# A change to a kernel

A Trainium2 kernel in raw Bass. Each change is traced through the code before it is run; then its result is given, and at the end why.

## The inputs

From the reference program:

~~~python
D_MODEL = 1024
BATCH = 1
SEQ = 256
DEPTH = 2
EPS = 1e-6
CHUNK = 128
RET_HEADS = 4
RET_DK = 256
RET_DV = 512
RET_QK = RET_HEADS * RET_DK
RET_V = RET_HEADS * RET_DV
ROPE_BASE = 10000.0
SSD_INNER = 2 * D_MODEL
SSD_HEADDIM = 64
SSD_HEADS = SSD_INNER // SSD_HEADDIM
SSD_GROUPS = 4
SSD_HPG = SSD_HEADS // SSD_GROUPS
SSD_STATE = 128
SSD_CONV = 4
SSD_BC = SSD_GROUPS * SSD_STATE
SSD_CONV_CH = SSD_INNER + 2 * SSD_BC
D_FF = -(-8 * D_MODEL // (3 * 256)) * 256
IN_SIZES = (RET_QK, RET_QK, RET_V, RET_V, SSD_INNER, SSD_CONV_CH, SSD_HEADS, D_MODEL, D_MODEL)
D_IN = sum(IN_SIZES)
GRID_W = 64
CTX_LEN = 256
N_HEADS = 8
Q_LORA = 256
KV_LORA = 128
QK_NOPE = 64
QK_ROPE = 32
V_HEAD = 64
ATT_WIDTH = N_HEADS * V_HEAD
ATT_SCALE = (QK_NOPE + QK_ROPE) ** -0.5
Q_BLOCK = 128
FOURIER_WIDTH = 256
POOL_WINDOWS = (2, 4, 8, 16)
POOL_GROUP = 64
POOL_WIDTH = POOL_GROUP * len(POOL_WINDOWS)
N_BRANCH = 3
PEER_HEADS = 8
N_KEYS = 128
N_EXPERTS = N_KEYS * N_KEYS
def setup_inputs(seed=0):
    out = dict(first_inputs(seed))
    for name, value in second_inputs(seed + 1).items():
        if name != "x":
            out[name + "_2"] = value
    return out
def setup_inputs(seed=0):
    import zlib
    import numpy as np
    out = dict(_drawn_inputs(seed))
    spreads = {}
    factors = {'d_skip': 4.579,
     'ssd_norm_w': 3.056,
     'ctx_2': 3.904,
     'b_mod_2': 3.782,
     'norm1_g_2': 6.611,
     'norm2_g_2': 35.968,
     'b_gate_2': 8.0,
     'q_norm_g_2': 8.0,
     'kv_norm_g_2': 8.0,
     'pool_scale_2': 8.0,
     'final_g_2': 8.335}
    for name, (base, spread) in spreads.items():
        noise = np.random.default_rng([zlib.crc32(name.encode()), seed]).standard_normal(out[name].shape)
        drawn = base * np.exp(spread * noise) if base else spread * noise
        out[name] = __import__('jax').numpy.asarray(drawn.astype(out[name].dtype))
    for name, factor in factors.items():
        out[name] = (out[name] * factor).astype(out[name].dtype)
    return out
~~~

## The kernel

This version passes the check below. Parts that the changes do not touch are left out, as marked.

~~~python
from contextlib import ExitStack
import concourse.bass as bass
from concourse import mybir
import numpy as np
P = 128
EPS = 1e-6
F32 = mybir.dt.float32
U32 = mybir.dt.uint32
ALU = mybir.AluOpType
ACT = mybir.ActivationFunctionType
AX = mybir.AxisListType
COLS = [("nmix", 8), ("nffn", 8), ("snw", 16), ("cw", 96), ("cb", 24),
# ... lines 13 to 17 left out
class Queue:
    def __init__(self, eng, sem):
        self.eng, self.sem, self.count, self.seen = eng, sem, 0, {}
    def wait(self, *tokens):
        for sem, value in tokens:
            if self.seen.get(sem.name, 0) < value:
                self.eng.wait_ge(sem, value)
                self.seen[sem.name] = value
    def __call__(self, issue, *tokens):
        self.wait(*tokens)
        issue(self.eng).then_inc(self.sem, 1)
        self.count += 1
        return (self.sem, self.count)
    def quiet(self, issue, *tokens):
        self.wait(*tokens)
        issue(self.eng)
    @property
    def last(self):
        return (self.sem, self.count)
class Lane:
    def __init__(self, sem):
        self.sem, self.count = sem, 0
    def start(self, q, issue, *tokens):
        q.wait(*tokens)
        issue(q.eng).then_inc(self.sem, 16)
        self.count += 16
        return (self.sem, self.count)
class Slot:
    def __init__(self, ap, lane=None):
        self.ap, self.lane, self.free, self.full = ap, lane, (), ()
class Ring:
    def __init__(self, slots):
        self.slots, self.at = slots, 0
    def take(self):
        s = self.slots[self.at % len(self.slots)]
        self.at += 1
        return s
class Arena:
    def __init__(self, base, start, size):
        self.base, self.start, self.size, self.at = base, start, size, 0
    def get(self, n, shape=None, parts=P):
        assert self.at + n <= self.size, (self.at, n, self.size)
        o = self.start + self.at
        self.at += n
        ap = self.base[0:parts, o:o + n]
        if shape is not None and len(shape) == 2:
            ap = ap.rearrange("p (a b) -> p a b", a=shape[0])
        elif shape is not None and len(shape) == 3:
# ... lines 66 to 77 stand in the diff
            return ctx.enter_context(nc.semaphore(name))
        PE = Queue(nc.tensor, sem("s_pe"))
        V = Queue(nc.vector, sem("s_v"))
        S = Queue(nc.scalar, sem("s_s"))
        G = Queue(nc.gpsimd, sem("s_g"))
        SP = Queue(nc.sync, sem("s_sp"))
        lane_c = Lane(sem("d_c"))
        lane_st = Lane(sem("d_st"))
        mods = nc.dram_tensor("mods", [2, 2, 6, 1024], F32, kind="Internal").ap()
        whole = Arena(big, 0, BIG_N)
        ident = whole.get(128)
        umask = whole.get(128)
        ones = whole.get(128)
        pmat = whole.get(96, parts=96)
        cols = whole.get(2 * NCOL, (2, NCOL))
        rows = whole.get(192, (2, 96))
        X = whole.get(2048, (2, 1024))
        C = whole.get(2048, (2, 1024))
        KC = whole.get(2048, (8, 256), parts=96)
        VC = whole.get(1024, (2, 512))
# ... lines 98 to 104 stand in the diff
        for l in range(2):
            o = 0
            for name, n in COLS:
# ... lines 108 to 115 left out
        consts = [
            (ident, t["ident"]), (umask, t["umask"]), (pmat, t["pmat"]),
            (cols.rearrange("p a b -> p (a b)"), t["cols"]),
            (rows.rearrange("p a b -> p (a b)"), t["rows"].to_broadcast([P, 192])),
            (X, t["x"].rearrange("a (t p) d -> p (a t) d", p=P)),
            (C, t["ctx"].rearrange("a (t p) d -> p (a t) d", p=P)),
        ]
        for dst, src in consts:
            cst = lane_c.start(SP, lambda e: e.dma_start(dst, src))
# ... lines 125 to 129 left out
                prep.append(V(lambda e: e.tensor_scalar(a, a, 0.5, None, ALU.mult), cst))
        ready = [cst, ones_ok, prep[-1]]
        for q in (PE, V, S, G):
# ... lines 133 to 145 stand in the diff
        def mm_end(o, lhsT, rhs, start, stop, *tokens):
            return PE(lambda e: e.matmul(o, lhsT, rhs, start=start, stop=stop), *tokens)
        def group(o, pairs, *tokens):
            n = len(pairs)
            for i, (a, b) in enumerate(pairs):
                f = mm_end if i == n - 1 else mm
                r = f(o, a, b, i == 0, i == n - 1, *tokens)
            return r
        def by_token(env, w, wt, hT, hT_ok, n=256, off=0):
            ps = env.psums.take()
            o = ps.ap[:, 0:2 * n].rearrange("p (t n) -> p t n", t=2)
            for tt in range(2):
                done = group(o[:, tt, :], [(hT[:, k, tt * P:tt * P + P], wt[:, k, off:off + n])
                                           for k in range(hT.shape[1])], w.full, *hT_ok, *ps.free)
            return ps, o, done
        def by_channel(env, w, wt, hT, hT_ok, m=2, off=0):
            ps = env.psums.take()
# ... lines 163 to 167 left out
        def bc(ap, n):
            return ap.unsqueeze(2).to_broadcast([ap.shape[0], ap.shape[1], n])
# ... lines 170 to 177 left out
        G.wait(half)
        def sumsq(sm, src, dump, i, *tokens):
            return S(lambda e: e.activation(dump, src, ACT.Square, accum_out=sm[:, i:i + 1]), *tokens)
        def transposed(env, blocks, dst, src_ok, dst_free, scale=None, eng=None):
# ... lines 182 to 192 left out
            elif eng is V:
                r = V(lambda e: e.tensor_copy(dst, o), done, *dst_free)
            else:
                r = S(lambda e: e.copy(dst, o), done, *dst_free)
            ps.free = (r,)
            return r
        def first_block(env, env2):
            ar = Arena(big, A0, A_SIZE)
            hT = ar.get(2048, (8, 256))
            wslots = [Slot(ar.get(2048), Lane(sem(f"wa{i}"))) for i in range(3)]
            env.wring = Ring(wslots)
            tok1 = Ring([Slot(ar.get(1024, (2, 512))) for _ in range(2)])
            tok2 = Ring([Slot(ar.get(1024, (2, 512))) for _ in range(2)])
            area = ar.get(6144, (24, 256))
            qk = area[:, 16:24, :]
            MT = ar.get(2048, (8, 256))
            cv = Ring([Slot(ar.get(512, (2, 256))) for _ in range(2)])
# ... lines 210 to 220 stand in the diff
            ca = lc.start(SP, lambda e: e.dma_start(rope.rearrange("p a b -> p (a b)"), t["rope"]))
            for q in (V, S):
                q.wait(ca)
            sm = small
            def norm_to_hT(scale_cols, x_ok, free):
                for tt in range(2):
                    ss = sumsq(sm, X[:, tt, :], hn[:, tt, :], tt, *x_ok, *free)
                r = rstd(sm, (ss,), 2, 1.0 / 1024, EPS)
                for tt in range(2):
                    h = V(lambda e: e.tensor_scalar(hn[:, tt, :], X[:, tt, :], sm[:, 8 + tt:9 + tt], None,
                                                    ALU.mult), r, ss)
                    for g in range(2):
                        ok = transposed(env2, [hn[:, tt, (4 * g + i) * P:(4 * g + i + 1) * P] for i in range(4)],
                                        hT[:, 4 * g:4 * g + 4, tt * P:(tt + 1) * P], (h,), free,
                                        scale=scale_cols[:, 4 * g:4 * g + 4])
                return ok
            for l in range(2):
                free = join()
# ... lines 239 to 242 left out
                    w = weights(env, t["w1"][l, nblk[0]], 2048)
                    nblk[0] += 1
                    return w, w.ap.rearrange("p (k n) -> p k n", k=8)
# ... lines 246 to 253 stand in the diff
                a = S(lambda e: e.activation(D[1], D[1], ACT.Exp), a)
                ea = S(lambda e: e.activation(D[5][:, 0:32], row[l, "alog"], ACT.Exp))
                a = V(lambda e: e.tensor_scalar(D[2], D[1], 2.0, None, ALU.add), a)
                a = V(lambda e: e.reciprocal(D[2], D[2]), a)
                a = V(lambda e: e.tensor_tensor(D[2], D[1], D[2], ALU.mult), a)
                a = V(lambda e: e.tensor_tensor(D[1], D[2], D[2], ALU.mult), a)
                a = V(lambda e: e.tensor_scalar(D[3], D[1], 1.0 / 17, 1.0 / 15, ALU.mult, ALU.add), a)
                for n in (13, 11, 9, 7, 5, 3, 1):
                    a = V(lambda e: e.tensor_tensor(D[3], D[3], D[1], ALU.mult), a)
                    a = V(lambda e: e.tensor_scalar(D[3], D[3], 1.0 / n, None, ALU.add), a)
                a = V(lambda e: e.scalar_tensor_tensor(D[3], D[3], 2.0, D[2], ALU.mult, ALU.mult), a)
                a = V(lambda e: e.scalar_tensor_tensor(D[4], D[0], 0.0, D[3], ALU.max, ALU.add), a)
                a = V(lambda e: e.scalar_tensor_tensor(d32[6], d32[4], -1.0, bcm(D[5][:, 0:32], 2),
                                                       ALU.mult, ALU.mult), a, ea)
                la = d32[6]
                la_ok = a
                ps = env2.psums.take()
# ... lines 271 to 314 left out
                for g in range(4):
# ... lines 316 to 381 left out
                    for tt in range(2):
# ... lines 383 to 389 left out
                        ss = sumsq(sm, zt, xt, tt, a)
# ... lines 391 to 400 left out
                def merge(first, y_ok):
                    for i in range(4):
# ... lines 403 to 406 left out
                        s_ok = S(lambda e: e.activation(s.ap, o, ACT.Tanh, scale=0.5), done, *s.free)
# ... lines 408 to 436 left out
                for h in range(4):
# ... lines 438 to 471 left out
                    Q, K = half[:, 0:2, :], half[:, 2:4, :]
# ... lines 473 to 481 left out
                    s_ok = V(lambda e: e.tensor_tensor(s2[:, 256:384], ps.ap[:, 256:384], rmask[:, h, 0:128],
# ... lines 483 to 489 left out
                    for tt, dd in ((0, d0), (1, d1)):
                        ss = sumsq(sm, yp[tt].ap[:, :], vs.ap[:, tt, :], tt, dd, d1)
# ... lines 492 to 504 left out
                for i in range(4):
# ... lines 506 to 509 left out
                    x_ok = V(lambda e: e.scalar_tensor_tensor(xc, o, 0.5, xc, ALU.mult, ALU.add), done)
# ... lines 511 to 529 left out
                for i in range(11):
                    w = weights(env, t["wd"][l, i], 2048)
                    wk = w.ap.rearrange("p (k n) -> p k n", k=2)
                    for k in range(2):
                        for tt in range(2):
                            for n in range(2):
                                ps = pss[2 * tt + n]
                                kk = 2 * i + k
# ... lines 538 to 542 left out
                for tt in range(2):
                    for n in range(2):
                        ps = pss[2 * tt + n]
                        xc = X[:, tt, 512 * n:512 * n + 512]
                        x_ok = V(lambda e: e.scalar_tensor_tensor(xc, ps.ap[:, :], 0.5, xc, ALU.mult, ALU.add), done)
                        ps.free = (x_ok,)
                yield
            free = join()
            fl = Lane(sem("d_fn"))
            fw = MT.rearrange("p a b -> p (a b)")[:, 0:1024]
            f_ok = fl.start(SP, lambda e: e.dma_start(fw, t["fnorm"][0].to_broadcast([P, 1024])), *free)
            full_norm(sm, X, hn, fw, f_ok)
        def full_norm(sm, X, dump, fw, f_ok):
            for tt in range(2):
                ss = sumsq(sm, X[:, tt, :], dump[:, tt, :], tt, V.last)
            r = rstd(sm, (ss,), 2, 1.0 / 1024, EPS)
            for tt in range(2):
                a = V(lambda e: e.scalar_tensor_tensor(X[:, tt, :], X[:, tt, :], sm[:, 8 + tt:9 + tt], fw,
                                                       ALU.mult, ALU.mult), r, f_ok)
            return a
        def modulation(env, ar):
            c2 = ar.get(16)
            c3 = ar.get(16)
# ... lines 566 to 579 stand in the diff
                        w = weights(env, t["wmod"][l, 4 * v + i], 2048)
                        wk = w.ap.rearrange("p (k n) -> p k n", k=8)
                        ps = env.psums.take()
                        done = group(ps.ap[0:2, 0:256], [(cc[:, k, :], wk[:, k, :]) for k in range(8)],
                                     w.full, a, *ps.free)
                        w.free = (done,)
                        o = 1024 * v + 256 * i
# ... lines 587 to 609 stand in the diff
                a = V(lambda e: e.scalar_tensor_tensor(h[:, tt, :], X[:, tt, :], sm[:, 8 + tt:9 + tt], sc,
                                                       ALU.mult, ALU.mult), r, g1)
                a = V(lambda e: e.tensor_tensor(h[:, tt, :], h[:, tt, :], sh, ALU.add), a)
                for g in range(2):
                    ok = transposed(env, [h[:, tt, (4 * g + i) * P:(4 * g + i + 1) * P] for i in range(4)],
                                    hT[:, 4 * g:4 * g + 4, tt * P:(tt + 1) * P], (a,), ())
                yield
            env.hT_ok = (ok,)
        def low_rank(env, sm, w, hT, hT_ok, n, off, wt, tmp, dst, gcols):
            ps, o, done = by_token(env, w, wt, hT, hT_ok, n=n, off=off)
            for tt in range(2):
                ss = sumsq(sm, o[:, tt, :], tmp[:, tt, :], tt, done)
            r = rstd(sm, (ss,), 2, 1.0 / n, EPS)
            for tt in range(2):
                a = V(lambda e: e.tensor_scalar(tmp[:, tt, :], o[:, tt, :], sm[:, 8 + tt:9 + tt], None, ALU.mult),
                      r, ss)
# ... lines 626 to 637 left out
        def keys_values(env, sm, ar, l, hT, K, Vv, cs):
            ckn = ar.get(256, (2, 128))
            ckvT = ar.get(256, (1, 256))
            rt = ar.get(512, (2, 256), parts=96) if cs is not None else None
            w = weights(env, t["wkv"][l], 8 * 160)
            wt = w.ap[:, 0:1280].rearrange("p (k n) -> p k n", k=8)
            ok = low_rank(env, sm, w, hT, env.hT_ok, P, 0, wt, ckn, ckvT, col[l, "kvg"])
            ps = env.psums.take()
            done = group(ps.ap[64:96, 0:256], [(wt[:, k, 128:160], hT[:, k, :]) for k in range(8)], *ps.free)
            w.free = (done,)
            if cs is None:
                r = S(lambda e: e.copy(K[64:96, :, :], bcm(ps.ap[64:96, 0:256], 8)), done)
                ps.free = (r,)
            else:
                z = V(lambda e: e.memset(rt[:, 0, :], 0.0))
                a = V(lambda e: e.tensor_copy(rt[64:96, 0, :], ps.ap[64:96, 0:256]), done, z)
                ps.free = (a,)
                a = rotated(env, rt[:, 0:1, :], 1, a, cs, rt[:, 1:2, :])
                r = S(lambda e: e.copy(K[64:96, :, :], bcm(rt[64:96, 0, :], 8)), a)
            yield
            w = weights(env, t["wukv"][l], 1024)
            for h in range(0, 8, 2):
                ps = env.psums.take()
                o = ps.ap[0:64, :].rearrange("p (n t) -> p n t", n=2)
                for i in range(2):
                    done = mm_end(o[:, i, :], w.ap[:, 64 * (h + i):64 * (h + i) + 64], ckvT[:, 0, :], True, True,
                                  w.full, ok, *ps.free)
                r2 = S(lambda e: e.copy(K[0:64, h:h + 2, :], o), done)
                ps.free = (r2,)
            for tt in range(2):
                ps = env.psums.take()
                done = mm_end(ps.ap[:, :], ckvT[:, 0, tt * P:tt * P + P], w.ap[:, 512:1024], True, True, *ps.free)
                r3 = V(lambda e: e.tensor_copy(Vv[:, tt, :], ps.ap[:, :]), done)
                ps.free = (r3,)
            w.free = (done,)
            yield
            env.kv_ok = (r, r2, r3)
        def mixer(env, sm, ar, l, hT, X, vec, rope_on):
# ... lines 676 to 682 stand in the diff
                Vv = ar.get(1024, (2, 512))
            else:
                K, Vv = KC, VC
            attT = ar.get(1024, (4, 256))
            mark = ar.at
            yield from keys_values(env, sm, ar, l, hT, K, Vv, cs)
# ... lines 689 to 692 left out
            prs = Ring([Slot(ar.get(512)) for _ in range(2)])
            pts = Ring([Slot(ar.get(512, (4, 128))) for _ in range(2)])
            rt = cqn.rearrange("p a b -> p (a b)")[0:96, :].rearrange("p (a b) -> p a b", a=2)
            w = weights(env, t["wcq"][l], 2048)
            ok = low_rank(env, sm, w, hT, env.hT_ok, 256, 0, w.ap.rearrange("p (k n) -> p k n", k=8),
                          cqn, cqT, col[l, "qg"])
            w.free = (PE.last,)
# ... lines 700 to 715 left out
            for tt in range(2):
                for h in range(8):
# ... lines 718 to 723 left out
                    sc = ps.ap[:, 0:nk * P]
# ... lines 725 to 729 left out
                    e_ok = S(lambda e: e.activation(pr, sc, ACT.Exp, bias=sm[:, c + 1:c + 2], scale=ATT_SCALE,
                                                    accum_out=sm[:, c + 2:c + 3]), a, *p.free)
                    ps.free = (e_ok,)
                    rc = V(lambda e: e.reciprocal(sm[:, c + 3:c + 4], sm[:, c + 2:c + 3]), e_ok)
# ... lines 734 to 736 left out
                    p.free = (PE.last,)
                    ps = env.psums.take()
                    vals = [VC[:, 0, :], VC[:, 1, :]] + ([Vv[:, 0, :], Vv[:, 1, :]] if rope_on else [])
                    done = group(ps.ap[:, 0:64], [(pt.ap[:, i, :], vals[i][:, 64 * h:64 * h + 64])
                                                  for i in range(nk)], pt_ok, *ps.free)
                    pt.free = (done,)
                    at_ok = V(lambda e: e.tensor_scalar(att[:, tt, 64 * h:64 * h + 64], ps.ap[:, 0:64],
                                                        sm[:, c + 3:c + 4], None, ALU.mult), done, rc)
                    ps.free = (at_ok,)
# ... lines 746 to 752 stand in the diff
            fT = ar.get(512, (2, 256))
            zp = ar.get(512, (2, 256))
            poT = ar.get(512, (2, 256))
            pyT = ar.get(512, (2, 256))
            sg = [ar.get(512, (2, 256)) for _ in range(3)]
            ty = ar.get(512, (2, 256))
            MT = ar.get(2048, (8, 256))
            m2 = ar.get(1024)
            hT_ok = env.hT_ok
            w = weights(env, t["wzf"][l], 2048)
            ps, o, done = by_channel(env, w, w.ap.rearrange("p (k n) -> p k n", k=8), hT, hT_ok)
            w.free = (done,)
            z_ok = S(lambda e: e.copy(zfT, o), done)
# ... lines 766 to 810 left out
            for c in range(4):
                s_ok = []
                for b in range(3):
# ... lines 814 to 816 left out
                    for m in range(2):
                        n = 8 * b + 2 * c + m
                        k = S(lambda e: e.activation(sg[b][:, m, :], o[:, m, :], ACT.Tanh, scale=0.5,
                                                     bias=col[l, "bg"][:, n:n + 1]), done, V.last)
                    ps.free = (k,)
                    s_ok.append(k)
# ... lines 823 to 825 left out
                for b, (src, k0, n, ok) in enumerate(((attT, 0, 4, aT), (fT, 4, 2, f_ok), (pyT, 6, 2, py_ok))):
                    ps = env.psums.take()
                    o = ps.ap[:, :].rearrange("p (m t) -> p m t", m=2)
                    for m in range(2):
                        done = group(o[:, m, :], [(wk[:, k0 + k, m * P:m * P + P], src[:, k, :])
                                                  for k in range(n)], w.full, ok, *ps.free)
                    dst = MT[:, 2 * c:2 * c + 2, :]
                    r = V(lambda e: e.scalar_tensor_tensor(dst if b == 0 else ty, sg[b], 1.0, o, ALU.add, ALU.mult),
                          done, s_ok[b], V.last)
                    ps.free = (r,)
                    if b:
# ... lines 837 to 843 stand in the diff
                w.free = (done,)
                a = V(lambda e: e.scalar_tensor_tensor(ty, o, 0.5, bcm(m2[:, 256 * i:256 * i + 256], 2),
                                                       ALU.mult, ALU.mult), done, k2, V.last)
                ps.free = (a,)
# ... lines 848 to 861 stand in the diff
            yield from modulate(env, sm, ar, X, l, vec, 3, "norm2", h2, hT)
# ... lines 863 to 874 stand in the diff
                w.free = (done,)
# ... lines 876 to 881 stand in the diff
                    for m in range(2):
# ... lines 883 to 930 stand in the diff
                V(lambda e: e.tensor_copy(sf, siu), a)
                a = V(lambda e: e.tensor_copy(ia, abu))
# ... lines 933 to 935 left out
                for s in range(2):
                    a = V(lambda e: e.tensor_tensor(oh3, bc(ia[:, s, :], 16), bcm(iot, 128), ALU.is_equal), a, k0)
# ... lines 938 to 970 stand in the diff
                                                           act[:, tt, k:k + 1]), s.full)
                    s.free = (a,)
# ... lines 973 to 979 stand in the diff
                        a = V(lambda e: e.scalar_tensor_tensor(u, u, 1.0, at, ALU.add, ALU.mult), a)
                        a = V(lambda e: e.tensor_tensor(at, u, gat[:, tt, :], ALU.mult), a)
                else:
                    w = act[:, tt, k:k + 1]
                    acc = h2[:, tt, :]
# ... lines 985 to 1008 stand in the diff
            ar = Arena(big, start, B_SIZE - 128)
            wb = [Slot(ar.get(2048), Lane(sem(f"wb{i}"))) for i in range(2)]
            env_b.wring = Ring(wb)
            mark = ar.at
            yield from modulation(env_b, ar)
            join()
            ar.at = mark
            yield from mix_phase(env_b, smallb, ar, 0, C, 1, False)
            join()
            yield from peer(env_b, smallb, start + mark, B_SIZE - 128 - mark, 9, glanes, 0, C, 1)
        def mix_phase(env, sm, ar, l, X, vec, rope_on):
            hT = ar.get(2048, (8, 256))
            mark = ar.at
            h = ar.get(2048, (2, 1024))
            yield from modulate(env, sm, ar, X, l, vec, 0, "norm1", h, hT)
            join()
            ar.at = mark
            yield from mixer(env, sm, ar, l, hT, X, vec, rope_on)
# ... lines 1027 to 1055 stand in the diff
        f_ok = env_x.rl.start(SP, lambda e: e.dma_start(fw, t["fnorm"][1].to_broadcast([P, 1024])))
# ... lines 1057 to 1067 stand in the diff
    i = np.arange(128)
    c["umask"] = (i[:, None] <= i[None, :]).astype(f)
    pm = np.zeros((96, 96), f)
# ... lines 1071 to 1077 left out
    cs = np.zeros((96, 2, 256), f)
    cs[0:64, 0] = 1.0
    for b, q in ((64, pos // 64), (80, pos % 64)):
        ang = (q.astype(f)[None, :] * inv[:, None]).astype(f)
        for o in (0, 8):
            cs[b + o:b + o + 8, 0] = np.cos(ang)
# ... lines 1084 to 1096 left out
    cc, ss = np.cos(ph), np.sin(ph)
# ... lines 1098 to 1108 left out
    c["iota16"] = np.tile(np.arange(16, dtype=f), (128, 1))
    return c
def chunks(w, n=256):
    L, K, N = w.shape
# ... lines 1113 to 1190 left out
~~~

## The check

Each version is built for the chip and then run in the instruction-level simulator with its race detector on. The run must end, and the outputs must be finite and agree with the reference within bounds. A version can fail by a data race, a semaphore race, a deadlock, NaN or inf, wrong values, a read of memory that it has not written, or a refusal by the build. The simulator fills memory that was never written with NaN and refuses most reads of bytes that still belong to an earlier tile.

## Change 1, to the kernel above

~~~diff
--- before.py
+++ after.py
@@ -66,12 +66,12 @@
             ap = ap.rearrange("p (a b c) -> p a b c", a=shape[0], b=shape[1])
         return ap
 class Env:
-    def __init__(self, wring, psums):
-        self.wring, self.psums = wring, psums
+    def __init__(self, wring, psums, q):
+        self.wring, self.psums, self.q = wring, psums, q
 def build(nc, t, out):
     ctx = ExitStack()
     with ctx:
-        BIG_N = 53100
+        BIG_N = 53184
         big = ctx.enter_context(nc.sbuf_tensor("big", [P, BIG_N], F32))
         banks = [ctx.enter_context(nc.psum_tensor(f"bank{i}", [P, 512], F32))[:, :] for i in range(8)]
         def sem(name):
@@ -98,7 +98,7 @@
         small = whole.get(64)
         smallb = whole.get(64)
         A0 = whole.at
-        A_SIZE = 27776
+        A_SIZE = 27264
         B0 = A0 + A_SIZE
         B_SIZE = BIG_N - B0
         col = {}
@@ -133,13 +133,13 @@
             q.wait(*ready)
         def join(*queues):
             tokens = [PE.last, V.last, S.last, G.last]
-            for q in queues or (PE, V, S, G, SP):
+            for q in queues or (PE, V, S, G):
                 q.wait(*tokens)
             return tokens
         def weights(env, src, n, *more):
             s = env.wring.take()
             ap = s.ap[:, 0:n]
-            s.full = s.lane.start(SP, lambda e: e.dma_start(ap, src), *s.free, *more)
+            s.full = s.lane.start(env.q, lambda e: e.dma_start(ap, src), *s.free, *more)
             return s
         def mm(o, lhsT, rhs, start, stop, *tokens):
             PE.quiet(lambda e: e.matmul(o, lhsT, rhs, start=start, stop=stop), *tokens)
@@ -210,11 +210,11 @@
             th = Ring([Slot(ar.get(512, (2, 256))) for _ in range(2)])
             sig = th
             dec = Ring([Slot(ar.get(384, (3, 128))) for _ in range(3)])
-            cbm = Ring([Slot(ar.get(384, (3, 128))) for _ in range(2)])
+            cbm = Ring([Slot(ar.get(384, (3, 128)))])
             tmp = Ring([Slot(ar.get(512)) for _ in range(2)])
             rmask = ar.get(1024, (4, 256))
             rope = ar.get(512, (2, 256))
-            dts = ar.get(64 * 12, (12, 64))
+            dts = ar.get(64 * 10, (10, 64))
             hn = area.rearrange("p a b -> p (a b)")[:, 0:2048].rearrange("p (t d) -> p t d", t=2)
             lc = Lane(sem("d_ca"))
             lc.start(SP, lambda e: e.dma_start(rmask.rearrange("p a b -> p (a b)"), t["rmask"]))
@@ -246,8 +246,8 @@
                 w = weights(env, t["w1dt"][l], 256)
                 ps, o, done = by_token(env, w, w.ap[:, 0:256].rearrange("p (k n) -> p k n", k=8), hT, hT_ok, n=32)
                 w.free = (done,)
-                D = [dts[:, i, :] for i in range(12)]
-                d32 = [dts[:, i, :].rearrange("p (t h) -> p t h", t=2) for i in range(12)]
+                D = [dts[:, i, :] for i in range(10)]
+                d32 = [dts[:, i, :].rearrange("p (t h) -> p t h", t=2) for i in range(10)]
                 a = V(lambda e: e.tensor_tensor(d32[0], o, bcm(row[l, "dtb"], 2), ALU.add), done)
                 ps.free = (a,)
                 a = V(lambda e: e.scalar_tensor_tensor(D[1], D[0], -1.0, D[0], ALU.mult, ALU.min), a)
@@ -566,14 +566,14 @@
             bm = ar.get(6144, parts=2)
             st = [Slot(ar.get(1024, parts=2), Lane(sem(f"d_ms{i}"))) for i in range(2)]
             lb = Lane(sem("d_bm"))
-            k = lb.start(SP, lambda e: e.dma_start(c2, t["c2"]))
+            k = lb.start(env.q, lambda e: e.dma_start(c2, t["c2"]))
             a = S(lambda e: e.activation(c3, c2, ACT.Tanh, scale=0.5), k)
             a = V(lambda e: e.scalar_tensor_tensor(c3, c3, 1.0, c2, ALU.add, ALU.mult), a)
             a = V(lambda e: e.tensor_scalar(c3, c3, 0.5, None, ALU.mult), a)
             cc = c3.rearrange("p (k v) -> p k v", k=8)
             stored = []
             for l in range(2):
-                b_ok = lb.start(SP, lambda e: e.dma_start(bm, t["bmod"][l].to_broadcast([2, 6144])), V.last)
+                b_ok = lb.start(env.q, lambda e: e.dma_start(bm, t["bmod"][l].to_broadcast([2, 6144])), V.last)
                 for v in range(6):
                     s = st[v % 2]
                     for i in range(4):
@@ -587,23 +587,24 @@
                         m = V(lambda e: e.tensor_tensor(s.ap[:, 256 * i:256 * i + 256], ps.ap[0:2, 0:256],
                                                         bm[:, o:o + 256], ALU.add), done, b_ok, *s.free)
                         ps.free = (m,)
-                        yield
-                    k = s.lane.start(SP, lambda e: e.dma_start(mods[l, :, v, :], s.ap), m)
+                        yield 3.5
+                    k = s.lane.start(env.q, lambda e: e.dma_start(mods[l, :, v, :], s.ap), m)
                     s.free = (k,)
                     stored.append(k)
             mod_ok.extend(stored[-2:])
-            SP.wait(*stored[-2:])
+            for q in (SP, G):
+                q.wait(*stored[-2:])
         mod_ok = []
         def modulate(env, sm, ar, X, l, vec, which, gname, h, hT):
             gb = ar.get(1024)
             sc = ar.get(1024)
             sh = ar.get(1024)
-            k1 = env.rl.start(SP, lambda e: e.dma_start(gb, t[gname][l].to_broadcast([P, 1024])))
-            k1 = env.rl.start(SP, lambda e: e.dma_start(sh, mods[l, vec, which:which + 1, :].to_broadcast([P, 1024])))
-            k1 = env.rl.start(SP, lambda e: e.dma_start(sc, mods[l, vec, which + 1:which + 2, :]
+            k1 = env.rl.start(env.q, lambda e: e.dma_start(gb, t[gname][l].to_broadcast([P, 1024])))
+            k1 = env.rl.start(env.q, lambda e: e.dma_start(sh, mods[l, vec, which:which + 1, :].to_broadcast([P, 1024])))
+            k1 = env.rl.start(env.q, lambda e: e.dma_start(sc, mods[l, vec, which + 1:which + 2, :]
                                                         .to_broadcast([P, 1024])))
             for tt in range(2):
-                ss = sumsq(sm, X[:, tt, :], h[:, tt, :], tt)
+                ss = sumsq(sm, X[:, tt, :], h[:, tt, :], tt, V.last)
             r = rstd(sm, (ss,), 2, 1.0 / 1024, EPS)
             g1 = V(lambda e: e.scalar_tensor_tensor(sc, sc, 1.0, gb, ALU.add, ALU.mult), k1)
             for tt in range(2):
@@ -676,7 +677,7 @@
             cs = None
             if rope_on:
                 cs = ar.get(512, (2, 256), parts=96)
-                ck = env.rl.start(SP, lambda e: e.dma_start(cs.rearrange("p a b -> p (a b)"), t["cs"]))
+                ck = env.rl.start(env.q, lambda e: e.dma_start(cs.rearrange("p a b -> p (a b)"), t["cs"]))
                 for q in (V,):
                     q.wait(ck)
                 K = ar.get(2048, (8, 256), parts=96)
@@ -746,7 +747,7 @@
                     yield
                 aT = transposed(env, [att[:, tt, i * P:i * P + P] for i in range(4)],
                                 attT[:, :, tt * P:tt * P + P], (at_ok,), ())
-            join(V, S, PE, G, SP)
+            tk = join()
             ar.at = mark
             zfT = ar.get(512, (2, 256))
             AB = ar.get(1024, (2, 512))
@@ -837,7 +838,7 @@
                         r = V(lambda e: e.tensor_tensor(dst, dst, ty, ALU.add), r)
                 w.free = (done,)
                 yield
-            k2 = env.rl.start(SP, lambda e: e.dma_start(m2, mods[l, vec, 2:3, :].to_broadcast([P, 1024])))
+            k2 = env.rl.start(env.q, lambda e: e.dma_start(m2, mods[l, vec, 2:3, :].to_broadcast([P, 1024])), *tk)
             for i in range(4):
                 w = weights(env, t["wout"][l, i], 2048)
                 ps, o, done = by_token(env, w, w.ap.rearrange("p (k n) -> p k n", k=8), MT, (r,))
@@ -848,14 +849,15 @@
                 xc = X[:, :, 256 * i:256 * i + 256]
                 a = V(lambda e: e.tensor_tensor(xc, xc, ty, ALU.add), a)
                 yield
-        def peer(env, sm, start, size, gslots, lanes, l, X, vec, more=None):
+        def peer(env, sm, start, size, gslots, lanes, l, X, vec, side=None):
+            roomy = side is not None
             ar = Arena(big, start, size)
             h2 = ar.get(2048, (2, 1024))
             act = ar.get(256, (2, 128))
             gat = ar.get(256, (2, 128))
             eix = ar.get(256, (2, 128)).bitcast(U32)
             iot = ar.get(16)
-            k0 = env.rl.start(SP, lambda e: e.dma_start(iot, t["iota16"]))
+            k0 = env.rl.start(env.q, lambda e: e.dma_start(iot, t["iota16"]), V.last)
             mark = ar.at
             hT = ar.get(2048, (8, 256))
             m3 = ar.at
@@ -863,12 +865,25 @@
             join()
             ar.at = m3
             SC = ar.get(4096, (2, 2048))
+            keys_at = ar.at
             keys = ar.get(2048, (16, 128))
-            kk = env.rl.start(SP, lambda e: e.dma_start(keys.rearrange("p a b -> p (a b)"), t["keys"][l]))
-            ar.at -= 2048
-            keys_at = ar.at
-            ar.at += 2048
+            kk = env.rl.start(env.q, lambda e: e.dma_start(keys.rearrange("p a b -> p (a b)"), t["keys"][l]),
+                              V.last, S.last)
             qts = Ring([Slot(ar.get(512, (2, 256))) for _ in range(2)])
+            svs = [ar.get(256, (16, 16)) for _ in range(2)]
+            sis = [ar.get(256, (16, 16)) for _ in range(2)]
+            def best(src, vals, idx, *tokens):
+                a = V(lambda e: e.max(vals[:, 0:8], src), V.last, *tokens)
+                b = V(lambda e: e.max_index(idx[:, 0:8], vals[:, 0:8], src), a)
+                a = V(lambda e: e.match_replace(src, vals[:, 0:8], src, -3.0e38), b)
+                a = V(lambda e: e.max(vals[:, 8:16], src), a)
+                V(lambda e: e.max_index(idx[:, 8:16], vals[:, 8:16], src), a)
+            def best_halves(i, s_ok):
+                for tt in range(2):
+                    for hp in (2 * i, 2 * i + 1):
+                        best(SC[:, tt, 128 * hp:128 * hp + 128], svs[tt][:, hp, :], sis[tt].bitcast(U32)[:, hp, :],
+                             s_ok)
+            before = None
             for i in range(8):
                 w = weights(env, t["wpq"][l, i], 2048)
                 ps, o, done = by_channel(env, w, w.ap.rearrange("p (k n) -> p k n", k=8), hT, env.hT_ok)
@@ -876,6 +891,8 @@
                 qt = qts.take()
                 q_ok = S(lambda e: e.copy(qt.ap, o), done, *qt.free)
                 ps.free = (q_ok,)
+                if before is not None:
+                    best_halves(i - 1, before)
                 ps = env.psums.take()
                 o = ps.ap[:, :].rearrange("p (t n) -> p t n", t=2)
                 for tt in range(2):
@@ -883,48 +900,34 @@
                         done = mm_end(o[:, tt, m * P:m * P + P], qt.ap[:, m, tt * P:tt * P + P],
                                       keys[:, 2 * i + m, :], True, True, q_ok, kk, *ps.free)
                 qt.free = (done,)
-                s_ok = S(lambda e: e.copy(SC[:, :, 256 * i:256 * i + 256], o), done)
-                ps.free = (s_ok,)
-                yield
-            tk = join()
+                before = S(lambda e: e.copy(SC[:, :, 256 * i:256 * i + 256], o), done)
+                ps.free = (before,)
+                yield 10
+            best_halves(7, before)
+            join()
             wk = Arena(big, start + keys_at, 2048)
             cand = wk.get(2048, (8, 256))
             wk2 = Arena(big, start + mark, 2048)
-            sv = wk2.get(256, (16, 16))
-            si = wk2.get(256, (16, 16))
             sf = wk2.get(256, (16, 16))
             tv = wk2.get(128, (8, 16))
             tp = wk2.get(128, (8, 16))
             ab = wk2.get(256, (2, 128))
             ia = wk2.get(256, (2, 128))
-            siu, tpu = si.bitcast(U32), tp.bitcast(U32)
+            tpu = tp.bitcast(U32)
             abu = ab.bitcast(U32)
-            def best(src, vals, idx):
-                a = V(lambda e: e.max(vals[:, 0:8], src), V.last)
-                b = V(lambda e: e.max_index(idx[:, 0:8], vals[:, 0:8], src), a)
-                a = V(lambda e: e.match_replace(src, vals[:, 0:8], src, -3.0e38), b)
-                a = V(lambda e: e.max(vals[:, 8:16], src), a)
-                V(lambda e: e.max_index(idx[:, 8:16], vals[:, 8:16], src), a)
-            for tt in range(2):
-                for hp in range(16):
-                    best(SC[:, tt, 128 * hp:128 * hp + 128], sv[:, hp, :], siu[:, hp, :])
-                    if hp % 4 == 3:
-                        yield
+            ix_ok = [None, None]
+            def rank(tt):
+                sv, siu = svs[tt], sis[tt].bitcast(U32)
                 sv4 = sv.rearrange("p (h two) k -> p h two k", two=2)
                 c4 = cand.rearrange("p h (i j) -> p h i j", i=16)
                 V(lambda e: e.tensor_tensor(c4, sv4[:, :, 0, :].unsqueeze(3).to_broadcast([P, 8, 16, 16]),
                                             sv4[:, :, 1, :].unsqueeze(2).to_broadcast([P, 8, 16, 16]), ALU.add), V.last)
                 for h in range(8):
                     best(cand[:, h, :], tv[:, h, :], tpu[:, h, :])
-                    if h % 2:
-                        yield
+                    yield 1.7
                 g3 = gat[:, tt, :].rearrange("p (h k) -> p h k", h=8)
                 a = V(lambda e: e.tensor_tensor(g3, tv, tv[:, :, 0:1].to_broadcast([P, 8, 16]), ALU.subtract), V.last)
-                a = S(lambda e: e.activation(g3, g3, ACT.Exp), a)
-                a = V(lambda e: e.tensor_reduce(sm[:, 32:40], g3, AX.X, ALU.add), a)
-                a = V(lambda e: e.tensor_scalar(sm[:, 32:40], sm[:, 32:40], 2.0, None, ALU.mult), a)
-                a = V(lambda e: e.reciprocal(sm[:, 32:40], sm[:, 32:40]), a)
-                a = V(lambda e: e.tensor_tensor(g3, g3, bc(sm[:, 32:40], 16), ALU.mult), a)
+                ex = S(lambda e: e.activation(g3, g3, ACT.Exp), a)
                 tp1 = tpu.rearrange("p h k -> p (h k)")
                 V(lambda e: e.tensor_scalar(abu[:, 0, :], tp1, 4, None, ALU.logical_shift_right), a)
                 a = V(lambda e: e.tensor_scalar(abu[:, 1, :], tp1, 15, None, ALU.bitwise_and))
@@ -938,33 +941,47 @@
                     a = V(lambda e: e.tensor_tensor(oh, oh, sf4[:, :, s, :].unsqueeze(2)
                                                     .to_broadcast([P, 8, 16, 16]), ALU.mult), a)
                     a = V(lambda e: e.tensor_reduce(ab[:, s, :], oh3, AX.X, ALU.add), a)
+                    yield 6
                 a = V(lambda e: e.scalar_tensor_tensor(ia[:, 0, :], ab[:, 0, :], 128.0, ab[:, 1, :],
-                                                       ALU.mult, ALU.add), a)
+                                                       ALU.mult, ALU.add), V.last)
                 a = V(lambda e: e.tensor_scalar(ia[:, 0, :], ia[:, 0, :], float(16384 * l), None, ALU.add), a)
-                ix_ok = V(lambda e: e.tensor_copy(eix[:, tt, :], ia[:, 0, :]), a)
-                yield
-            tk = join()
-            ar.at = mark
+                ix_ok[tt] = V(lambda e: e.tensor_copy(eix[:, tt, :], ia[:, 0, :]), a)
+                a = V(lambda e: e.tensor_reduce(sm[:, 32:40], g3, AX.X, ALU.add), ex)
+                a = V(lambda e: e.tensor_scalar(sm[:, 32:40], sm[:, 32:40], 2.0, None, ALU.mult), a)
+                a = V(lambda e: e.reciprocal(sm[:, 32:40], sm[:, 32:40]), a)
+                a = V(lambda e: e.tensor_tensor(g3, g3, bc(sm[:, 32:40], 16), ALU.mult), a)
+                yield 1
+            yield from rank(0)
+            if roomy:
+                others = [rank(1), side]
+            else:
+                yield from rank(1)
+                others = []
+                join()
+                ar.at = mark
             slots = [Slot(ar.get(1024), lanes[i]) for i in range(gslots)]
             rr = Ring(slots)
             def fetch(table, tt, k):
                 s = rr.take()
                 s.full = s.lane.start(G, lambda e: e.indirect_dma_start(
                     out=s.ap, out_offset=None, in_=table,
-                    in_offset=bass.IndirectOffsetOnAxis(ap=eix[:, tt, k:k + 1], axis=0)), ix_ok, *s.free)
+                    in_offset=bass.IndirectOffsetOnAxis(ap=eix[:, tt, k:k + 1], axis=0)), ix_ok[tt], *s.free)
                 return s
-            steps = [(0, tt, k) for tt in range(2) for k in range(128)] + \
-                    [(1, tt, k) for tt in range(2) for k in range(128)]
+            steps = [(kind, tt, k) for kind in range(2) for tt in range(2) for k in range(128)]
             ahead = []
             nxt = [0]
             def run_ahead():
                 while nxt[0] < len(steps) and len(ahead) < gslots:
                     kind, tt, k = steps[nxt[0]]
+                    if ix_ok[tt] is None:
+                        return
                     ahead.append(fetch(t["pup"] if kind else t["pdown"], tt, k))
                     nxt[0] += 1
-            run_ahead()
-            acc_ok = None
+            acc_ok = {}
             for n, (kind, tt, k) in enumerate(steps):
+                if tt == 1 and ix_ok[1] is None:
+                    yield from others.pop(0)
+                run_ahead()
                 s = ahead.pop(0)
                 if kind == 0:
                     a = V(lambda e: e.tensor_tensor_reduce(s.ap, s.ap, h2[:, tt, :], 1.0, 0.0, ALU.mult, ALU.add,
@@ -973,7 +990,7 @@
                     if k == 127:
                         at = act[:, tt, :]
                         u = small_g[:, 0:128]
-                        a = V(lambda e: e.tensor_tensor(u, at, at, ALU.mult), a)
+                        a = V(lambda e: e.tensor_tensor(u, at, at, ALU.mult), V.last)
                         a = V(lambda e: e.tensor_scalar(u, u, 0.044715, 1.0, ALU.mult, ALU.add), a)
                         a = V(lambda e: e.tensor_tensor(u, u, at, ALU.mult), a)
                         a = S(lambda e: e.activation(u, u, ACT.Tanh, scale=GELU_C), a)
@@ -985,24 +1002,32 @@
                     if k == 0:
                         a = V(lambda e: e.tensor_scalar(acc, s.ap, w, None, ALU.mult), s.full, V.last)
                     else:
-                        a = V(lambda e: e.scalar_tensor_tensor(acc, s.ap, w, acc, ALU.mult, ALU.add), s.full, a)
+                        a = V(lambda e: e.scalar_tensor_tensor(acc, s.ap, w, acc, ALU.mult, ALU.add), s.full,
+                              acc_ok[tt])
+                    acc_ok[tt] = a
                     s.free = (a,)
                 run_ahead()
-                yield
-            tk = join()
+                if n % 8 == 7 and others:
+                    if next(others[0], "over") == "over":
+                        others.pop(0)
+                yield 1.5
+            for o in others:
+                yield from o
+            join()
             m5 = slots[0].ap
-            k5 = env.rl.start(SP, lambda e: e.dma_start(m5, mods[l, vec, 5:6, :].to_broadcast([P, 1024])))
+            k5 = env.rl.start(env.q, lambda e: e.dma_start(m5, mods[l, vec, 5:6, :].to_broadcast([P, 1024])),
+                              V.last)
             for tt in range(2):
-                a = V(lambda e: e.tensor_tensor(h2[:, tt, :], h2[:, tt, :], m5, ALU.mult), k5)
+                a = V(lambda e: e.tensor_tensor(h2[:, tt, :], h2[:, tt, :], m5, ALU.mult), k5, V.last)
                 a = V(lambda e: e.tensor_tensor(X[:, tt, :], X[:, tt, :], h2[:, tt, :], ALU.add), a)
             join()
         small_g = whole.get(0)
         gsm = Arena(big, B0, 128)
         small_g = gsm.get(128)
         glanes = [Lane(sem(f"d_g{i}")) for i in range(16)]
-        env_a = Env(None, Ring([Slot(banks[i]) for i in range(4)]))
-        env_a2 = Env(None, Ring([Slot(banks[i]) for i in range(4, 6)]))
-        env_b = Env(None, Ring([Slot(banks[i]) for i in range(6, 8)]))
+        env_a = Env(None, Ring([Slot(banks[i]) for i in range(4)]), SP)
+        env_a2 = Env(None, Ring([Slot(banks[i]) for i in range(4, 6)]), SP)
+        env_b = Env(None, Ring([Slot(banks[i]) for i in range(6, 8)]), G)
         env_b.rl = Lane(sem("d_rl"))
         def context_stream():
             start = B0 + 128
@@ -1027,29 +1052,34 @@
         def drain(gen):
             for _ in gen:
                 pass
-        STREAMS(first_block(env_a, env_a2), context_stream())
+        STREAMS(first_block(env_a, env_a2), context_stream(), 0.95)
         join()
-        env_x = Env(None, Ring([Slot(banks[i]) for i in range(8)]))
-        env_x.rl = env_b.rl
-        ar = Arena(big, A0, A_SIZE)
-        env_x.wring = Ring([Slot(ar.get(2048), Lane(sem(f"wx{i}"))) for i in range(3)])
+        env_x = Env(None, Ring([Slot(banks[i]) for i in range(6)]), SP)
+        env_s = Env(None, Ring([Slot(banks[i]) for i in range(6, 8)]), SP)
+        env_x.rl = Lane(sem("d_rx"))
+        env_s.rl = Lane(sem("d_rs"))
+        X_SIZE = BIG_N - A0
+        ar = Arena(big, A0, X_SIZE)
+        env_x.wring = env_s.wring = Ring([Slot(ar.get(2048), Lane(sem(f"wx{i}"))) for i in range(5)])
         xmark = ar.at
+        SIDE = 8300
+        def context_keys():
+            ar = Arena(big, BIG_N - SIDE, SIDE)
+            hT = ar.get(2048, (8, 256))
+            mark = ar.at
+            h = ar.get(2048, (2, 1024))
+            yield from modulate(env_s, smallb, ar, C, 1, 1, 0, "norm1", h, hT)
+            join()
+            ar.at = mark
+            yield from keys_values(env_s, smallb, ar, 1, hT, KC, VC, None)
         for l in range(2):
             ar.at = xmark
-            if l == 1:
-                hT = ar.get(2048, (8, 256))
-                mark = ar.at
-                h = ar.get(2048, (2, 1024))
-                drain(modulate(env_x, smallb, ar, C, 1, 1, 0, "norm1", h, hT))
-                join()
-                ar.at = mark
-                drain(keys_values(env_x, smallb, ar, 1, hT, KC, VC, None))
-                join()
-                ar.at = xmark
+            SP.wait(*join())
             drain(mix_phase(env_x, small, ar, l, X, 0, True))
-            join()
-            drain(peer(env_x, small, A0 + xmark, A_SIZE - xmark, 14, glanes, l, X, 0))
-        join()
+            SP.wait(*join())
+            drain(peer(env_x, small, A0 + xmark, X_SIZE - xmark - SIDE, 11, glanes, l, X, 0,
+                       side=iter(()) if l else context_keys()))
+        SP.wait(*join())
         ar.at = xmark
         fw = ar.get(1024)
         dump = ar.get(2048, (2, 1024))
@@ -1057,11 +1087,18 @@
         a = full_norm(small, X, dump, fw, f_ok)
         k = lane_st.start(SP, lambda e: e.dma_start(out.rearrange("a (t p) d -> p (a t) d", p=P), X), a)
         SP.wait(k)
-def STREAMS(a, b):
-    for _ in b:
-        pass
-    for _ in a:
-        pass
+def STREAMS(a, b, pace):
+    ta = tb = 0.0
+    live = {"a": a, "b": b}
+    while live:
+        which = "b" if "b" in live and (tb <= ta * pace or "a" not in live) else "a"
+        step = next(live[which], "over")
+        if step == "over":
+            del live[which]
+        elif which == "a":
+            ta += step or 7
+        else:
+            tb += step or 7
 def constants():
     f = np.float32
     c = {"ident": np.eye(128, dtype=f)}
~~~

### Trace

1. Hunks in order.
- `Env` gains `q`.
- `BIG_N` goes 53100 to 53184 and `A_SIZE` 27776 to 27264.
- `join` loses SP from its default queues.
- `weights` issues on `env.q`.
- `first_block` has one `cbm` slot instead of two, and `dts` has 10 rows instead of 12.
- `modulation` and `modulate` load and store on `env.q`. SP and G both wait on the last two stores, and `sumsq` takes `V.last`.
- `mixer`: the `cs` load is on `env.q`. The mid-phase join becomes `tk = join()`, and `m2` takes `*tk`.
- `peer`: top-k runs during scoring, `svs`/`sis` are per `tt`, `rank` is a generator, `side` is interleaved, and `ix_ok` is per `tt`.
- Envs: `env_x` has banks 0-5 and `env_s` banks 6-7. New lanes are `d_rx` and `d_rs`, the ring has five slots, and `context_keys` lives in the last 8300 columns.
- `STREAMS` now interleaves its two generators.

2. Space. `cbm` gives back 384 columns and `dts` 128, so 512 in all, which is 27776 - 27264. The A arena still fits if it fitted before. `big` takes 53184 * 4 = 212736 bytes per partition. The Trainium skill's SBUF page gives about 208 KiB usable, which leaves almost nothing. No other SBUF tensor is printed.

3. `peer` layout.
- `h2` 2048, `act`, `gat` and `eix` 768, and `iot` 16 put `mark` at 2832.
- `hT` puts `m3` at 4880, `SC` ends at 8976, `keys` at 11024, `qts` at 12048, `svs` at 12560 and `sis` at 13072.
- Roomy: 11 slots end at 13072 + 11264 = 24336.
- Non-roomy: 2832 + 9 * 1024 = 12048.
- The available sizes depend on `NCOL`, whose list is partly left out. With about 200 columns, the X side has roughly 26 thousand and the B side roughly 13.3 thousand. Nothing printed contradicts a fit.

4. Can the interleaved streams deadlock? Every token is produced by an instruction already traced, so program order always satisfies every wait. The SP wait on `stored[-2:]` refers to stores issued earlier on G. The streams use banks 0-5 and 6-7, `small` and `smallb`, and regions A and B. `glanes` and `small_g` are printed only in B's `peer`. No cycle shows.

5. `join` without SP. After it, PE, V, S and G have all waited for the last compute tokens, but SP has not. Every later DMA on SP into reused columns therefore needs its own tokens or an earlier wait on SP. The sites include:
- `weights` passes `*s.free`, and on the X path the first loads into the ring slots follow `SP.wait(*join())`. This is covered.
- The `first_block` `fw` load passes `*free`. This is covered.
- `modulate` in `mix_phase` follows `SP.wait(*join())`. This is covered.
- `k0` in `peer` follows `SP.wait(*join())` too, and so does `modulate` there.
- `kk` passes `V.last, S.last`. PE's last reads of those columns precede the S or V evacuations, so this is covered.
- `m2` passes `*tk`, and `m5` passes `V.last`.
- `ck` is `env.rl.start(env.q, lambda e: e.dma_start(cs.rearrange("p a b -> p (a b)"), t["cs"]))`, with no token.

6. Where does `cs` lie? `mix_phase` does `hT = ar.get(2048...)`, `mark = ar.at`, `h = ar.get(2048, (2, 1024))`, then `modulate`, `join()`, `ar.at = mark`, `mixer`. In `mixer`, with `rope_on` true, `cs = ar.get(512, (2, 256), parts=96)` is the first allocation. So `cs` is columns 0-511 from `mark` on partitions 0-95, which is exactly `h[0:96, 0, 0:512]`.

7. What has SP waited for when it reaches `ck`? For `env_x`, `q` is SP.
- l = 0: `SP.wait(*join())`, then `modulate` issues `gb`, `sh` and `sc` on SP without tokens, and the next SP instruction is `ck`.
- `modulate`'s other work on `h` is on S, V and PE: `sumsq` dumps squares into `h[:, tt, :]`, V writes `h` twice per `tt`, and PE transposes it.
- `join()` puts waits on PE, V, S and G only.
- `rstd` and the middle of `transposed` are partly left out. No printed call hands them SP, and SP is reached only through `env.q` or by name.

The fourth SP DMA therefore starts right behind the first three, while `h` is still being produced and read.

8. Does something else order it? The `V` wait on `ck` comes after `modulate`, so it orders the consumers of `cs` behind the load. It does not order the load behind `h`'s users. `sumsq` on S waits only for `V.last`, with no tie to `ck`. The DMA write of `cs` and S's write of `h[:, 0, 0:512]` touch the same bytes with nothing between them, and so do V's writes and PE's reads. The Trainium skill's overview states that engines synchronise only through semaphores. Before the change the default `join()` included SP and closed this. The context stream calls `mixer` with `rope_on` False, so it never loads `cs`. The fault first arises at l = 0 of the X loop, and again at l = 1.

9. Same place, second effect. `d_rx` at l = 0 is awaited by V at 48 for `gb`, `sh` and `sc`. `ck` adds 16 more and can be in flight before that wait passes. The Trainium skill's DMA page warns that two DMAs in flight sharing one semaphore let a later one fill the earlier one's count. So the wait at 48 can be met with part of `sc` not landed. This is a semaphore race from the same missing order. It stays secondary, because S's dump into `h` comes ahead of V's wait for `k1`.

10. Remaining places.
- `context_keys` uses `d_rs` for three loads waited together, then only ring weights, since `cs` is None there. Its columns are the last 8300, of which `modulate` takes 2048 + 2048 + 3072 = 7168. The side work touches `KC`/`VC` after the layer 0 mixer has finished.
- `fetch` with `ix_ok[1]` None is guarded in `run_ahead`, and the loop drains `others.pop(0)` first.
- `acc_ok[tt]` chains the accumulator per `tt`.

None of these fails on the printed lines.

11. Weighing. The certain fault is the unordered `cs` load over live `h` on every schedule of the X path. The semaphore overlap on `d_rx` is the rival, and wrong rows of `h` could follow if no detector ran. Memory accesses to `h` come first, so the forecast is a data race reported between the SP DMA into `cs` and the engines using `h`.

Verdict before the run: it fails with a data race (chance of passing: 4 in 100).

### Result

The version failed with a data race.

~~~text
RaceCondition: Single-core race (core 0)
WRITE(big) without proper synchronization with prior op WRITE(big) which is Activation instruction #430, but this WRITE is only synchronized with Activation instructions through #429. The current op is SDMA packets on HWDGE queue of SP (qSPDynamicHW) engines 0,1,2,3,4,5,6,7,8,9,10,11,12,13,14,15 (#225 on engine 0).
Prior Instruction I-13408 : ACT Activation wait:S[s_g]>=25 out=[dt.float32@big_set+20618:[[53184, 128], [1, 1024]], dt.float32@big_set+8202:[[53184, 128], [1, 1]]] in=[dt.float32@big_set+1034:[[53184, 128], [1, 1024]], 0, 1, 0] func=ActivationFunctionType.Square  update:S[s_s]++1
Current Instruction I-13463 :  SP DMACopy out=[dt.float32@big_set+20618:[[53184, 96], [1, 512]]] in=[dt.float32@in_cs_set:[[512, 96], [1, 512]]] queue=qSPDynamicHW mode=Copy oob_is_err=True cce_op=AluOpType.bypass single_packet=False ant_dge_precooked=True  update:S[d_rx]+=16
~~~

## Trying a fix

Steps 6 to 8 found it: I-13463 is `ck` writing `cs` at 20618; I-13408 is `sumsq` filling `h` there. `env.q` must wait on `mix_phase`'s join. Separately, widened `X_SIZE` puts gather slot 3 (34714 to 35737) over `small_g` (35594 to 35721), so `peer` needs its own scratch.

~~~diff
--- before.py
+++ after.py
@@ -858,4 +858,5 @@
             eix = ar.get(256, (2, 128)).bitcast(U32)
             iot = ar.get(16)
+            gelu_u = ar.get(128)
             k0 = env.rl.start(env.q, lambda e: e.dma_start(iot, t["iota16"]), V.last)
             mark = ar.at
@@ -990,5 +991,5 @@
                     if k == 127:
                         at = act[:, tt, :]
-                        u = small_g[:, 0:128]
+                        u = gelu_u
                         a = V(lambda e: e.tensor_tensor(u, at, at, ALU.mult), V.last)
                         a = V(lambda e: e.tensor_scalar(u, u, 0.044715, 1.0, ALU.mult, ALU.add), a)
@@ -1047,5 +1048,5 @@
             h = ar.get(2048, (2, 1024))
             yield from modulate(env, sm, ar, X, l, vec, 0, "norm1", h, hT)
-            join()
+            env.q.wait(*join())
             ar.at = mark
             yield from mixer(env, sm, ar, l, hT, X, vec, rope_on)
~~~

SP now waits for the users of `h` before `ck`, and V has passed its wait for 48 on `d_rx` by then. The scratch raises `peer` to 24464 of 26314 columns on the X path and 13200 of 13366 on the context path. Both fit, and no gather slot covers it. A further ordering fault in the newly interleaved streams or in left-out lines remains the main risk, so passing is likely but not certain. Chance of passing: 75 in 100.

The patched version passed the check.

The pass bears out the missing SP wait, in the simulator only, as the patched version was not run on a chip. The wait cures the race; `ck` is SP's next instruction, so the same tokens passed to `ck` would have ordered it alike. The scratch hunk was not tested alone, so the `small_g` overlap rests on the addresses. `small_g`, for which `gsm` still reserves 128 columns, has no printed user left.

## Why change 1 failed

The deciding rule is the simulator's ordering rule: a write must be ordered after the earlier accesses to its bytes. Engines synchronise only through semaphores, as step 8 has it. Before the change, SP in the default `join()` protected these columns. On a chip the rope table could land early and be overwritten by `h`, or corrupt `h` before PE reads it (not run).

The trace in hindsight. The verdict was right. Steps 5 to 8 decided it, tracing `ck` to an SP queue that `join` no longer holds.

One sentence of step 4 is false: "`glanes` and `small_g` are printed only in B's `peer`". `peer` is shared, and the X loop passes `glanes` too. Step 10's "None of these fails on the printed lines" is false for `fetch`. With A0 at 8330, X's gather slots start at 18570 + 13072 = 31642, which is how slot 3 comes to lie over `small_g`. At n = 127 the gather for step 135 (135 mod 11 = 3) is already issued, unordered with `u`'s writes. No run showed this fault by itself.

Step 9's `d_rx` overlap is gone in the patched version: SP's wait includes V's work after V's wait at 48.

Step 3 guessed `NCOL`; the message's addresses give 181.

To carry over. When a join stops covering a DMA-issuing queue, list every transfer on that queue that touches recycled columns and find the token, or the earlier wait on that queue, that orders it after their old users; also recheck fixed scratch addresses when an arena grows over them.
